# A change to a kernel

A Trainium2 kernel in Tile for eight cores. Each change is traced through the code before it is run; then its result is given, and at the end why.

## The inputs

From the reference program:

~~~python
D_MODEL = 1024
BATCH = 1
SEQ = 256
DEPTH = 1
CONV_DIM = D_MODEL
CONV_WIDTH = 3
N_HEADS = 16
HEAD_DIM = 64
ATTN_DIM = N_HEADS * HEAD_DIM
MOBA_BLOCK = 256
TOP_BLOCKS = 3
Q_CHUNK = 32
ROPE_THETA = 10000.0
IN_PROJ_DIM = 3 * CONV_DIM + 3 * ATTN_DIM + 2 * D_MODEL
N_EXPERTS = 32
TOP_K = 4
D_FF = D_MODEL
SWIGLU_LIMIT = 7.0
SWIGLU_ALPHA = 1.702
MOE_BLOCK = 128
EPS = 1e-5
kernel_name = "hybrid_gated_conv_moba_moe_block"
_drawn_inputs = setup_float32
def setup_float32(seed: int = 0) -> dict:
    key = jax.random.key(0)
    ks = jax.random.split(key, 16)
    f32 = jnp.float32
    nrm = lambda k, shape, fan_in: jax.random.normal(k, shape, f32) * (fan_in ** -0.5)
    return {
        "x": jax.random.normal(ks[0], (BATCH, SEQ, D_MODEL), f32),
        "norm_mix_g": 1.0 + 0.02 * jax.random.normal(ks[1], (D_MODEL,), f32),
        "w_in": nrm(ks[2], (D_MODEL, IN_PROJ_DIM), D_MODEL),
        "conv_w": nrm(ks[3], (CONV_WIDTH, CONV_DIM), CONV_WIDTH),
        "w_conv_out": nrm(ks[4], (CONV_DIM, D_MODEL), CONV_DIM),
        "w_attn_out": nrm(ks[5], (ATTN_DIM, D_MODEL), ATTN_DIM),
        "w_out": nrm(ks[6], (D_MODEL, D_MODEL), D_MODEL),
        "norm_ffn_g": 1.0 + 0.02 * jax.random.normal(ks[7], (D_MODEL,), f32),
        "router_w": nrm(ks[8], (D_MODEL, N_EXPERTS), D_MODEL),
        "router_b": 0.01 * jax.random.normal(ks[9], (N_EXPERTS,), f32),
        "w_gate_up": nrm(ks[10], (N_EXPERTS, D_MODEL, 2 * D_FF), D_MODEL),
        "b_gate_up": 0.02 * jax.random.normal(ks[11], (N_EXPERTS, 2 * D_FF), f32),
        "w_down": nrm(ks[12], (N_EXPERTS, D_FF, D_MODEL), D_FF),
        "b_down": 0.02 * jax.random.normal(ks[13], (N_EXPERTS, D_MODEL), f32),
        "norm_final_g": 1.0 + 0.02 * jax.random.normal(ks[14], (D_MODEL,), f32),
    }
def setup_float32(seed=0):
    import zlib
    import numpy as np
    out = dict(_drawn_inputs(seed))
    spreads = {}
    factors = {'b_gate_up': 5.658, 'b_down': 6.434, 'norm_final_g': 2.879}
    for name, (base, spread) in spreads.items():
        noise = np.random.default_rng([zlib.crc32(name.encode()), seed]).standard_normal(out[name].shape)
        drawn = base * np.exp(spread * noise) if base else spread * noise
        out[name] = __import__('jax').numpy.asarray(drawn.astype(out[name].dtype))
    for name, factor in factors.items():
        out[name] = (out[name] * factor).astype(out[name].dtype)
    return out
def setup_inputs():
    return {k: jnp.asarray(v).astype(jnp.bfloat16) for k, v in setup_float32(0).items()}
~~~

## The kernel

This version passes the check below. Lines that stand in the diff are not repeated here, as marked.

~~~python
import numpy as np
import ml_dtypes
import concourse.bass as bass
from concourse import mybir
BF = mybir.dt.bfloat16
F16 = mybir.dt.float16
F32 = mybir.dt.float32
AF = mybir.ActivationFunctionType
ALU = mybir.AluOpType
AX = mybir.AxisListType
GROUPS = [list(range(8))]
EPS = 1e-5
CAP = 64
RING = 56
DEPTH = 4
NGU = 64
NPIECE = 96
def input_shard_spec():
    sh = ("core_a", "core_b", "hbm")
    return {
        "w_in": (None, sh),
        "conv_w": (None, sh),
        "w_conv_out": (None, sh),
        "w_attn_out": (None, sh),
        "w_out": (sh, None),
        "w_gate_up": (sh, None, None),
        "b_gate_up": (sh, None),
        "w_down": (sh, None, None),
        "b_down": (sh, None),
    }
def _constants():
    p = np.arange(128)
    ident = np.eye(128)
    mask = np.where(p[None, :] <= p[:, None], 0.0, -1e30)
    cbf = np.concatenate([ident, mask, ident / 8], axis=1).astype(ml_dtypes.bfloat16)
    inv = (np.float32(10000.0) ** (-(np.arange(32, dtype=np.float32)) / np.float32(32))).astype(np.float32)
    ang = np.arange(256, dtype=np.float32)[None, :] * inv[p % 32][:, None]
    rot = np.zeros((128, 128))
    for m in range(128):
        if m % 64 < 32:
            rot[m + 32, m] = -1.0
        else:
            rot[m - 32, m] = 1.0
    crope = np.concatenate([rot, np.cos(ang), np.sin(ang)], axis=1).astype(np.float16)
    lower = (p[:, None] < p[None, :]).astype(np.float32)
    z = np.zeros((128, 240))
    z[p, 112 + p % 16] = 1.0
    iota = np.broadcast_to(np.arange(CAP), (128, CAP))
    m16 = (p[:, None] % 16 == p[None, :] % 16).astype(np.float32)
    c16 = np.concatenate([ident, lower, m16, z, iota], axis=1).astype(np.float16)
    blk = np.zeros((16, 1024 + 4 * CAP + 128))
    for c in range(16):
        blk[c, c * 64 : (c + 1) * 64] = 1.0
    for e in range(4):
        blk[e, 1024 + e * CAP : 1024 + (e + 1) * CAP] = 2.0
    for j in range(8):
        blk[j, 1280 + j * 16 : 1280 + (j + 1) * 16] = 1.0
    return cbf, crope, c16, blk.astype(np.float16)
def kernel(tc, ins, outs):
    nc = tc.nc
    out = outs[0]
    cbf_np, crope_np, c16_np, blk_np = _constants()
    cbf_d = nc.inline_tensor(cbf_np, "cbf_d")
    crope_d = nc.inline_tensor(crope_np, "crope_d")
    c16_d = nc.inline_tensor(c16_np, "c16_d")
    blk_d = nc.inline_tensor(blk_np, "blk_d")
    pid_v = nc.vector.partition_id()
    with (
        tc.sbuf_pool(name="wring", bufs=RING) as wpool,
        tc.sbuf_pool(name="keep", bufs=1) as keep,
    ):
        wdma = []
        def weight_piece(n):
            if n < NGU:
                e, k, half = n // 16, (n // 2) % 8, n % 2
                t = wpool.tile([128, 1024], BF, tag="w", name=f"wgu{n}")
                src = ins["w_gate_up"][e].rearrange("(p k) f -> p k f", k=8)[:, k, half * 1024 : (half + 1) * 1024]
            else:
                m = n - NGU
                cb, e, half = m // 8, (m // 2) % 4, m % 2
                t = wpool.tile([128, 4, 256], BF, tag="w", name=f"wd{n}")
                src = ins["w_down"][e].rearrange("(c p) f -> p c f", p=128)[
                    :, half * 4 : half * 4 + 4, cb * 256 : (cb + 1) * 256
                ]
            d = nc.sync.dma_start(out=t[:], in_=src)
            if len(wdma) >= DEPTH:
                tc.add_manual_dep(
                    d.ins,
                    wdma[-DEPTH].ins.name,
                    mybir.DependencyInfo(mybir.DependencyClass.Sync, mybir.DependencyReason.DATA),
                    reason="bounded queue",
                )
            wdma.append(d)
            return t
        pieces = {}
# ... lines 96 to 108 stand in the diff
        c16 = keep.tile([128, 128 * 3 + 240 + CAP], F16, name="c16")
        m32 = keep.tile([128, 128], F32, name="m32")
        blk = keep.tile([16, 1024 + 4 * CAP + 128], F16, name="blk")
        bgu = keep.tile([16, 4, 128], BF, name="bgu")
        bdn = keep.tile([4, 1024], BF, name="bdn")
        grow = keep.tile([8, 2, 128], BF, name="grow")
        gfb = keep.tile([128, 2, 128], F32, name="gfb")
        ones16 = keep.tile([128, 128], F16, name="ones16")
        ident16, lower16, m16c = c16[:, 0:128], c16[:, 128:256], c16[:, 256:384]
        zsel = c16[:, 384:624]
        iota16 = c16[:, 624 : 624 + CAP]
        nc.vector.memset(ones16[:], 1.0)
        epst = keep.tile([128, 1], F32, name="epst")
        dummy = keep.tile([128, 1], F32, name="dummy")
        nc.vector.memset(epst[:], EPS)
        nc.scalar.activation(out=dummy[:], in_=epst[:], func=AF.Sqrt)
        def rsqrt_mean(dst, src):
            nc.scalar.activation(out=dst, in_=src, func=AF.Sqrt, scale=1.0 / 1024, bias=epst[:])
            nc.vector.reciprocal(dst, dst)
        def preload(func, after):
            nc.scalar.activation(out=dummy[:], in_=after, func=func, scale=0.0, bias=epst[:])
# ... lines 130 to 135 stand in the diff
            X = [A.tile([128, 1024], BF, name=f"X{t}") for t in range(2)]
            for t in range(2):
# ... lines 138 to 154 stand in the diff
                nc.sync.dma_start(out=w[:], in_=ins[nm].rearrange("(p r) c -> p r c", r=8))
                WO[nm] = w
# ... lines 157 to 212 stand in the diff
                nc.tensor.matmul(
                    zp[c // 2][:, c % 2, :],
                    lhsT=win[k][:, c * 128 : (c + 1) * 128],
                    rhs=xT[k][:],
                    start=(k == 0 and c % 2 == 0),
                    stop=(k == 7 and c % 2 == 1),
                )
            for k in range(6):
                for c in range(8):
                    zmm(k, c)
            for c in range(8):
                for k in (6, 7):
                    zmm(k, c)
                if c % 2 == 1:
                    i = c // 2
                    if i % 2 == 0:
# ... lines 229 to 236 stand in the diff
            U = A.tile([128, 258], F32, name="U")
            nc.vector.memset(U[:, 0:2], 0.0)
            qz = A.tile([128, 2, 256], F16, name="qz")
# ... lines 240 to 260 stand in the diff
            nc.vector.tensor_tensor(out=r2[:], in0=Zr[:], in1=sinb, op=ALU.mult)
            kT = A.tile([128, 256], F16, name="kT")
            for h in range(2):
                sl = slice(64 * h, 64 * h + 64)
# ... lines 265 to 274 stand in the diff
            )
# ... lines 276 to 349 stand in the diff
                Yb.append(y)
            mt = [A.tile([128, 256], F32, name=f"mt{b}") for b in range(2)]
            nc.vector.tensor_mul(mt[0][:], SG[:, 0, :], Yb[0][:])
            nc.vector.tensor_mul(mt[1][:], SG[:, 1, :], Yb[1][:])
# ... lines 354 to 360 stand in the diff
                    dps[t, f] = psum(f"d{t}{f}", [128, 512])
                    nc.tensor.matmul(
                        dps[t, f][:], lhsT=ident8, rhs=X[t][:, f * 512 : (f + 1) * 512], start=True, stop=False
                    )
            for t in range(2):
                for f in range(2):
                    fs = slice(f * 512, (f + 1) * 512)
                    nc.tensor.matmul(
                        dps[t, f][:], lhsT=m16[:, t * 128 : (t + 1) * 128], rhs=wout[:, fs], start=False, stop=True
                    )
                    if f == 0:
                        nc.vector.tensor_copy(PD[:, t, fs], dps[t, f][:])
# ... lines 373 to 379 stand in the diff
                    F[:],
                    lhsT=zsel[:, 112 - 16 * j : 240 - 16 * j],
                    rhs=RX[:, :, j * 128 : (j + 1) * 128],
                    start=(j == 0),
                    stop=(j == 7),
                )
            sf = A.tile([128, 2], F32, name="sf")
            jf = A.tile([128, 2, 128], F32, tag="y0", name="jf")
            nc.scalar.activation(out=jf[:, 0, :], in_=F[:, 0, :], func=AF.Square, accum_out=sf[:, 0:1])
            nc.scalar.activation(out=jf[:, 1, :], in_=F[:, 1, :], func=AF.Square, accum_out=sf[:, 1:2])
            nc.vector.tensor_copy(h32[:], F[:])
            sfp = psum("sfp", [128, 2])
            nc.tensor.matmul(sfp[:], lhsT=m32[:], rhs=sf[:], start=True, stop=True)
# ... lines 393 to 421 stand in the diff
            ex = A.tile([16, 2, 32], F32, name="ex")
            sw = A.tile([16, 2], F32, name="sw")
            W = A.tile([16, 2, 32], F32, name="W")
            for t in range(2):
                nc.vector.max(out=m8[:, t, :], in_=L[:, t, :])
            nc.vector.tensor_scalar_mul(nm[:], m8[:, :, 0], -1.0)
            for t in range(2):
                nc.scalar.activation(out=ex[:, t, :], in_=L[:, t, :], func=AF.Exp, bias=nm[:, t : t + 1])
                nc.vector.tensor_scalar(
                    out=mk[:, t, :], in0=L[:, t, :], scalar1=m8[:, t, 3:4], scalar2=None, op0=ALU.is_ge
                )
            for t in range(2):
                nc.vector.scalar_tensor_tensor(
                    out=ex[:, t, :],
                    in0=ex[:, t, :],
                    scalar=1.0,
                    in1=mk[:, t, :],
                    op0=ALU.mult,
                    op1=ALU.mult,
                    accum_out=sw[:, t : t + 1],
                )
# ... lines 443 to 455 stand in the diff
            wloc = WA[:, :, bass.ds(pid_v * 4, 4)]
            nc.vector.tensor_scalar(out=ml[:], in0=wloc, scalar1=0.0, scalar2=None, op0=ALU.is_gt)
            nc.vector.tensor_scalar_mul(wl[:], wloc, 0.5)
            pos = psum("pos", [128, 2, 4])
            nc.tensor.matmul(pos[:, 0, :], lhsT=lower16, rhs=ml[:, 0, :], start=True, stop=True)
            nc.tensor.matmul(pos[:, 1, :], lhsT=lower16, rhs=ml[:, 1, :], start=True, stop=False)
            nc.tensor.matmul(pos[:, 1, :], lhsT=ones16[:], rhs=ml[:, 0, :], start=False, stop=True)
            pm = A.tile([128, 2, 4], F32, name="pm")
            nc.vector.tensor_scalar(
                out=pm[:], in0=ml[:], scalar1=-4096.0, scalar2=4096.0, op0=ALU.mult, op1=ALU.add
            )
            nc.vector.tensor_add(pm[:], pm[:], pos[:])
            OH = [A.tile([128, 4, CAP], F16, name=f"OH{t}") for t in range(2)]
            OHW = A.tile([128, 2, 4, CAP], F16, tag="y1", name="OHW")
            for t in range(2):
                nc.vector.tensor_tensor(
                    out=OH[t][:],
                    in0=pm[:, t, :].unsqueeze(2).to_broadcast([128, 4, CAP]),
                    in1=iota16.unsqueeze(1).to_broadcast([128, 4, CAP]),
                    op=ALU.is_equal,
                )
            for t in range(2):
                nc.gpsimd.tensor_tensor(
                    out=OHW[:, t, :, :],
                    in0=OH[t][:],
                    in1=wl[:, t, :].unsqueeze(2).to_broadcast([128, 4, CAP]),
                    op=ALU.mult,
                )
            for k in range(8):
                xs = psum(f"xs{k}", [128, 4 * CAP])
                for t in range(2):
                    nc.tensor.matmul(
                        xs[:],
                        lhsT=HA[t][:, k::8],
                        rhs=OH[t][:].rearrange("p e s -> p (e s)"),
                        start=(t == 0),
                        stop=(t == 1),
                    )
                if k % 2 == 0:
                    nc.vector.tensor_copy(xsT[:, k, :], xs[:])
                else:
                    nc.scalar.copy(xsT[:, k, :], xs[:])
            for e in range(4):
                st = psum(f"st{e}", [CAP, 256], F16)
                for t in range(2):
                    nc.tensor.transpose(st[:, t * 128 : (t + 1) * 128], OHW[:, t, e, :], ident16)
                nc.scalar.copy(SelW[:, e, :], st[:])
        with (
            tc.sbuf_pool(name="ph2", bufs=2, reuse_waits="tile") as B,
            tc.psum_pool(name="ps2", bufs=1) as PS,
        ):
            aTs = []
            for e in range(4):
                G = PS.tile([128, 8, CAP], F32, tag="g", bufs=2, name=f"G{e}")
                Up = PS.tile([128, 8, CAP], F32, tag="u", bufs=2, name=f"U{e}")
                for half, dst in enumerate((G, Up)):
                    nc.tensor.matmul(
                        dst[:].rearrange("p c s -> p (c s)"),
                        lhsT=bgu[:, e, :],
                        rhs=blk[:, half * 512 : (half + 1) * 512],
                        start=True,
                        stop=False,
                    )
                for k in range(8):
                    for half, dst in enumerate((G, Up)):
                        w = pieces[e * 16 + 2 * k + half]
                        for c in range(8):
                            nc.tensor.matmul(
                                dst[:, c, :],
                                lhsT=w[:, c * 128 : (c + 1) * 128],
                                rhs=xsT[:, k, e * CAP : (e + 1) * CAP],
                                start=False,
                                stop=(k == 7 and c == 7),
                            )
                issue(RING + 16 * e, RING + 16 * (e + 1))
                g = B.tile([128, 8, CAP], F32, tag="g", name=f"g{e}")
                th = B.tile([128, 8, CAP], F32, tag="th", name=f"th{e}")
                u = B.tile([128, 8, CAP], F32, tag="u", name=f"u{e}")
                aT = B.tile([128, 8, CAP], F16, tag="aT", bufs=4, name=f"aT{e}")
                nc.vector.tensor_scalar_min(g[:], G[:], 7.0)
                nc.scalar.activation(out=th[:], in_=g[:], func=AF.Tanh, scale=0.851)
                nc.vector.tensor_scalar(out=u[:], in0=Up[:], scalar1=7.0, scalar2=-7.0, op0=ALU.min, op1=ALU.max)
                nc.vector.scalar_tensor_tensor(
                    out=g[:], in0=th[:], scalar=1.0, in1=g[:], op0=ALU.add, op1=ALU.mult
                )
                nc.vector.scalar_tensor_tensor(
                    out=aT[:], in0=u[:], scalar=1.0, in1=g[:], op0=ALU.add, op1=ALU.mult
                )
                aTs.append(aT)
            preload(AF.Sqrt, aTs[3][:, 0, 0:1])
            h16 = B.tile([128, 2, 128], F16, name="h16", bufs=1)
# ... lines 547 to 555 stand in the diff
                        lhsT=blk[0:4, 1024 + e * CAP : 1024 + (e + 1) * CAP],
                        rhs=bdn[:, cb * 256 : (cb + 1) * 256],
                        start=True,
                        stop=False,
                    )
                    for c in range(8):
                        w = pieces[NGU + cb * 8 + e * 2 + c // 4]
                        nc.tensor.matmul(
                            Yp[:], lhsT=aTs[e][:, c, :], rhs=w[:, c % 4, :], start=False, stop=(c == 7)
                        )
                    y16 = B.tile([CAP, 256], F16, tag="y16", name=f"y{cb}{e}")
                    if e % 2 == 0:
# ... lines 568 to 611 stand in the diff
~~~

## The check

Each version is built for the chip and then run in the instruction-level simulator with its race detector on. The run must end, and the outputs must be finite and agree with the reference within bounds. A version can fail by a data race, a semaphore race, a deadlock, NaN or inf, wrong values, a read of memory that it has not written, or a refusal by the build. The simulator fills memory that was never written with NaN and refuses most reads of bytes that still belong to an earlier tile. Tile gives a tile its slot at its first write; tiles of one tag take their slots in the order in which the code first writes them, while other ready work may be reordered; a deadlock over slots is found when the kernel is built.

## Change 1, to the kernel above

~~~diff
--- before.py
+++ after.py
@@ -96,13 +96,16 @@
         def issue(n0, n1):
             for n in range(n0, min(n1, NPIECE)):
                 pieces[n] = weight_piece(n)
-        def exchange(*specs):
-            with tc.collective(replica_groups=GROUPS, shared_outs=[s[0] for s in specs], sems=1) as cc:
-                inc = 0
-                for dst, src, kw in specs:
-                    inc += cc.remote_dma_broadcast_einops(dst, src, remote_sem=cc.sems[0], **kw)
-                cc.wait_inc(cc.sems[0], inc, acquire=[s[0] for s in specs])
+        def send(cc, sem, *specs):
+            inc = 0
+            for dst, src, kw in specs:
+                inc += cc.remote_dma_broadcast_einops(dst, src, remote_sem=cc.sems[sem], **kw)
+            cc.wait_inc(cc.sems[sem], inc, acquire=[s[0] for s in specs])
         HA = [keep.tile([128, 1024], F16, name=f"HA{t}") for t in range(2)]
+        ZR = keep.tile([128, 8, 256], F16, name="ZR")
+        PAA = keep.tile([128, 8, 2, 256], F16, name="PAA")
+        RX = keep.tile([128, 2, 1024], F16, name="RX")
+        WA = keep.tile([128, 2, 32], F32, name="WA")
         h32 = keep.tile([128, 2, 128], F32, name="h32")
         xsT = keep.tile([128, 8, 4 * CAP], F16, name="xsT")
         SelW = keep.tile([CAP, 4, 256], F16, name="SelW")
@@ -130,6 +133,11 @@
         with (
             tc.sbuf_pool(name="ph1", bufs=1) as A,
             tc.psum_pool(name="ps1", bufs=8) as PS,
+            tc.collective(
+                replica_groups=GROUPS,
+                shared_outs=[t[:] for t in (ZR, PAA, RX, HA[0], HA[1], WA)],
+                sems=5,
+            ) as cc,
         ):
             def psum(name, shape, dt=F32):
                 return PS.tile(shape, dt, tag="ps", name=name)
@@ -138,17 +146,17 @@
                 nc.sync.dma_start(out=X[t][:], in_=ins["x"][0, t * 128 : (t + 1) * 128, :])
             cbf = A.tile([128, 384], BF, name="cbf")
             ident_bf, mask_bf, ident8 = cbf[:, 0:128], cbf[:, 128:256], cbf[:, 256:384]
-            nc.scalar.dma_start(out=cbf[:], in_=cbf_d[:, :])
             gmix_b = A.tile([128, 8], BF, name="gmix_b")
-            nc.scalar.dma_start(out=gmix_b[:], in_=ins["norm_mix_g"].rearrange("(p k) -> p k", k=8))
+            nc.sync.dma_start(out=c16[:], in_=c16_d[:, :])
+            nc.sync.dma_start(out=gmix_b[:], in_=ins["norm_mix_g"].rearrange("(p k) -> p k", k=8))
             wins = [A.tile([128, 2, 1024], BF, tag=f"w{i}", name=f"win{i}") for i in range(4)]
             win = [wins[k // 2][:, k % 2, :] for k in range(8)]
             for k in range(8):
                 nc.sync.dma_start(out=win[k], in_=ins["w_in"].rearrange("(p k) f -> p k f", k=8)[:, k, :])
+            nc.sync.dma_start(out=cbf[:], in_=cbf_d[:, :])
             crope = A.tile([128, 640], F16, name="crope")
-            nc.scalar.dma_start(out=crope[:], in_=crope_d[:, :])
+            nc.sync.dma_start(out=crope[:], in_=crope_d[:, :])
             rot16, cos16, sin16 = crope[:, 0:128], crope[:, 128:384], crope[:, 384:640]
-            nc.scalar.dma_start(out=c16[:], in_=c16_d[:, :])
             WO = {}
             for nm in ("w_conv_out", "w_attn_out"):
                 w = A.tile([128, 8, 128], BF, name=nm + "_t")
@@ -157,56 +165,50 @@
             wout = A.tile([128, 1024], BF, name="wout")
             nc.sync.dma_start(out=wout[:], in_=ins["w_out"][:, :])
             cw_b = A.tile([128, 3], BF, name="cw_b")
+            rw_b = A.tile([128, 8, 32], BF, name="rw_b")
+            rb_b = A.tile([1, 32], BF, name="rb_b")
+            nc.gpsimd.dma_start(out=blk[:], in_=blk_d[:, :])
+            for i, nm in enumerate(("norm_ffn_g", "norm_final_g")):
+                nc.gpsimd.dma_start(out=grow[:, i, :], in_=ins[nm].rearrange("(j c) -> j c", j=8))
             nc.gpsimd.dma_start(out=cw_b[:], in_=ins["conv_w"].rearrange("t c -> c t"))
-            rw_b = A.tile([128, 8, 32], BF, name="rw_b")
             nc.gpsimd.dma_start(out=rw_b[:], in_=ins["router_w"].rearrange("(j c) e -> c j e", c=128))
-            rb_b = A.tile([1, 32], BF, name="rb_b")
             nc.gpsimd.dma_start(out=rb_b[:], in_=ins["router_b"].rearrange("(o e) -> o e", o=1))
-            nc.gpsimd.dma_start(out=blk[:], in_=blk_d[:, :])
             nc.gpsimd.dma_start(out=bgu[:], in_=ins["b_gate_up"].rearrange("e (c p) -> c e p", p=128))
             nc.gpsimd.dma_start(out=bdn[:], in_=ins["b_down"][:, :])
-            for i, nm in enumerate(("norm_ffn_g", "norm_final_g")):
-                nc.gpsimd.dma_start(out=grow[:, i, :], in_=ins[nm].rearrange("(j c) -> j c", j=8))
             issue(0, RING)
-            junk = [A.tile([128, 1024], BF, tag=f"j{t}", name=f"junk{t}") for t in range(2)]
-            ss = [A.tile([128, 1], F32, name=f"ss{t}") for t in range(2)]
-            nc.scalar.activation(out=junk[0][:], in_=X[0][:], func=AF.Square, accum_out=ss[0][:])
-            nc.vector.scalar_tensor_tensor(
-                out=junk[1][:], in0=X[1][:], scalar=1.0, in1=X[1][:], op0=ALU.mult, op1=ALU.mult, accum_out=ss[1][:]
-            )
+            junk = [A.tile([128, 512], BF, tag=f"j{h}", name=f"junk{h}") for h in range(2)]
+            xs16 = [A.tile([128, 1024], F16, name=f"xs16{t}") for t in range(2)]
+            rstds = []
+            for t in range(2):
+                sa = A.tile([128, 1], F32, name=f"sa{t}")
+                sd = A.tile([128, 1], F32, name=f"sd{t}")
+                rstd = A.tile([128, 1], F32, name=f"rstd{t}")
+                nc.scalar.activation(out=junk[0][:], in_=X[t][:, 0:512], func=AF.Square, accum_out=sa[:])
+                nc.vector.scalar_tensor_tensor(
+                    out=junk[1][:],
+                    in0=X[t][:, 512:1024],
+                    scalar=1.0,
+                    in1=X[t][:, 512:1024],
+                    op0=ALU.mult,
+                    op1=ALU.mult,
+                    accum_out=sd[:],
+                )
+                nc.vector.tensor_add(sd[:], sd[:], sa[:])
+                rsqrt_mean(rstd[:], sd[:])
+                nc.vector.tensor_scalar_mul(xs16[t][:], X[t][:], rstd[:])
+                rstds.append(rstd)
+            preload(AF.Exp, rstds[1][:])
             gmix = A.tile([128, 8], F32, name="gmix")
             nc.vector.tensor_copy(gmix[:], gmix_b[:])
-            diag = []
-            rstds = []
-            for t in range(2):
-                rstd = A.tile([128, 1], F32, name=f"rstd{t}")
-                rhi = A.tile([128, 1], BF, name=f"rhi{t}")
-                rlo = A.tile([128, 1], F32, name=f"rlo{t}")
-                dg = A.tile([128, 2, 128], BF, name=f"diag{t}")
-                rsqrt_mean(rstd[:], ss[t][:])
-                rstds.append(rstd)
-                nc.vector.tensor_copy(rhi[:], rstd[:])
-                nc.vector.tensor_sub(rlo[:], rstd[:], rhi[:])
-                nc.vector.tensor_scalar_mul(dg[:, 0, :], ident_bf, rstd[:])
-                nc.vector.tensor_scalar_mul(dg[:, 1, :], ident_bf, rlo[:])
-                diag.append(dg)
             xT = [A.tile([128, 256], F16, name=f"xT{k}") for k in range(8)]
             for k in range(8):
-                xp = psum(f"xp{k}", [128, 256])
+                xp = psum(f"xp{k}", [128, 256], F16)
                 for t in range(2):
-                    for h in range(2):
-                        nc.tensor.matmul(
-                            xp[:, t * 128 : (t + 1) * 128],
-                            lhsT=X[t][:, k::8],
-                            rhs=diag[t][:, h, :],
-                            start=(h == 0),
-                            stop=(h == 1),
-                        )
+                    nc.tensor.transpose(xp[:, t * 128 : (t + 1) * 128], xs16[t][:, k::8], ident16)
                 if k % 2 == 0:
                     nc.vector.tensor_scalar_mul(xT[k][:], xp[:], gmix[:, k : k + 1])
                 else:
                     nc.scalar.activation(out=xT[k][:], in_=xp[:], func=AF.Copy, scale=gmix[:, k : k + 1])
-            preload(AF.Exp, rstds[1][:])
             ZS = A.tile([128, 8, 256], F16, name="ZS")
             zp = [psum(f"z{i}", [128, 2, 256]) for i in range(4)]
             def zmm(k, c):
@@ -229,8 +231,7 @@
                         nc.vector.tensor_copy(ZS[:, 2 * i : 2 * i + 2, :], zp[i][:])
                     else:
                         nc.scalar.copy(ZS[:, 2 * i : 2 * i + 2, :], zp[i][:])
-            ZR = A.tile([128, 8, 256], F16, name="ZR")
-            exchange((ZR[:], ZS[:], dict(rearrange="R p S f -> S p R f")))
+            send(cc, 0, (ZR[:], ZS[:], dict(rearrange="R p S f -> S p R f")))
             cw = A.tile([128, 3], F32, name="cw")
             nc.vector.tensor_copy(cw[:], cw_b[:])
             nc.vector.tensor_copy(m32[:], m16c)
@@ -240,21 +241,35 @@
             nc.gpsimd.memset(qz[:], 0.0)
             vz = A.tile([128, 2, 2, 128], F16, name="vz")
             nc.gpsimd.memset(vz[:], 0.0)
-            rw = A.tile([128, 8, 32], F32, name="rw")
-            nc.gpsimd.tensor_copy(rw[:], rw_b[:])
+            oz = A.tile([128, 2, 128], F16, name="oz")
+            nc.gpsimd.memset(oz[:], 0.0)
+            for h in range(2):
+                nc.gpsimd.memset(oz[:, h, 64 * h : 64 * h + 64], 1.0)
             rb = A.tile([1, 32], F32, name="rb")
             nc.vector.tensor_copy(rb[:], rb_b[:])
             one32 = A.tile([1, 16], F32, name="one32")
             nc.vector.memset(one32[:], 1.0)
             id32 = A.tile([128, 128], F32, name="id32")
-            nc.vector.tensor_copy(id32[:], ident_bf)
+            nc.vector.tensor_copy(id32[:], ident16)
             gp = psum("gp", [128, 2, 128])
             nc.tensor.matmul(gp[:], lhsT=blk[0:8, 1280:1408], rhs=grow[:], start=True, stop=True)
             nc.scalar.copy(gfb[:], gp[:])
+            gtp = psum("gtp", [128, 8])
+            nc.tensor.matmul(gtp[:], lhsT=grow[:, 0, :], rhs=ident_bf[0:8, 0:8], start=True, stop=True)
+            gt = A.tile([128, 8], F32, name="gt")
+            nc.scalar.copy(gt[:], gtp[:])
+            rw = A.tile([128, 8, 32], F32, name="rw")
+            nc.gpsimd.tensor_tensor(
+                out=rw[:], in0=rw_b[:], in1=gt[:].unsqueeze(2).to_broadcast([128, 8, 32]), op=ALU.mult
+            )
+            rbp = psum("rbp", [16, 32])
+            nc.tensor.matmul(rbp[:], lhsT=one32[:], rhs=rb[:], start=True, stop=True)
+            rbb = A.tile([16, 32], F32, name="rbb")
+            nc.scalar.copy(rbb[:], rbp[:])
             Zr = psum("Zr", [128, 2, 256])
             nc.tensor.matmul(Zr[:], lhsT=rot16, rhs=ZR[:, 3:5, :], start=True, stop=True)
-            r1 = A.tile([128, 2, 256], F32, name="r1")
-            r2 = A.tile([128, 2, 256], F32, name="r2")
+            r1 = A.tile([128, 2, 256], F16, name="r1")
+            r2 = A.tile([128, 2, 256], F16, name="r2")
             cosb = cos16.unsqueeze(1).to_broadcast([128, 2, 256])
             sinb = sin16.unsqueeze(1).to_broadcast([128, 2, 256])
             nc.vector.tensor_tensor(out=r1[:], in0=ZR[:, 3:5, :], in1=cosb, op=ALU.mult)
@@ -265,10 +280,51 @@
                 nc.vector.tensor_add(qz[sl, h, :], r1[sl, 0, :], r2[sl, 0, :])
             nc.vector.tensor_add(kT[:], r1[:, 1, :], r2[:, 1, :])
             nc.gpsimd.tensor_mul(U[:, 2:258], ZR[:, 1, :], ZR[:, 2, :])
+            vp = psum("vp", [128, 2, 128], F16)
+            for t in range(2):
+                nc.tensor.transpose(vp[:, t, :], ZR[:, 5, t * 128 : (t + 1) * 128], ident16)
+            for h in range(2):
+                sl = slice(64 * h, 64 * h + 64)
+                nc.scalar.copy(vz[:, h, :, sl], vp[:, :, sl])
+            mx = A.tile([128, 2, 2], F32, name="mx")
+            nb = A.tile([128, 2, 2], F32, name="nb")
+            Pe = [A.tile([128, 384], F16, name=f"Pe{h}") for h in range(2)]
+            PT = [A.tile([128, 384], F16, name=f"PT{h}") for h in range(2)]
+            segs = (slice(0, 128), slice(128, 384))
+            S = []
+            for h in range(2):
+                s = psum(f"S{h}", [128, 384])
+                nc.tensor.matmul(s[:, 0:128], lhsT=qz[:, h, 0:128], rhs=kT[:, 0:128], start=True, stop=False)
+                nc.tensor.matmul(s[:, 0:128], lhsT=ident_bf, rhs=mask_bf, start=False, stop=True)
+                nc.tensor.matmul(s[:, 128:384], lhsT=qz[:, h, 128:256], rhs=kT[:, 0:256], start=True, stop=False)
+                nc.tensor.matmul(s[:, 256:384], lhsT=ident_bf, rhs=mask_bf, start=False, stop=True)
+                S.append(s)
+            for h in range(2):
+                for c in range(2):
+                    nc.vector.reduce_max(out=mx[:, h, c : c + 1], in_=S[h][:, segs[c]], axis=AX.X)
+                nc.vector.tensor_scalar_mul(nb[:, h, :], mx[:, h, :], -0.125)
+                for c in range(2):
+                    nc.scalar.activation(
+                        out=Pe[h][:, segs[c]], in_=S[h][:, segs[c]], func=AF.Exp, scale=0.125, bias=nb[:, h, c : c + 1]
+                    )
+            for h in range(2):
+                pt = psum(f"pt{h}", [128, 384], F16)
+                for b in range(3):
+                    nc.tensor.transpose(pt[:, b * 128 : (b + 1) * 128], Pe[h][:, b * 128 : (b + 1) * 128], ident16)
+                if h == 0:
+                    nc.vector.tensor_copy(PT[h][:], pt[:])
+                else:
+                    nc.scalar.copy(PT[h][:], pt[:])
+            AT = psum("AT", [128, 256])
+            SU = psum("SU", [128, 256])
+            for h in range(2):
+                for dst, wt in ((AT, lambda c: vz[:, h, c, :]), (SU, lambda c: oz[:, h, :])):
+                    nc.tensor.matmul(dst[:], lhsT=wt(0), rhs=PT[h][:, 0:256], start=(h == 0), stop=False)
+                    nc.tensor.matmul(dst[:, 128:256], lhsT=wt(1), rhs=PT[h][:, 256:384], start=False, stop=(h == 1))
             y0 = A.tile([128, 256], F32, tag="y0", name="y0")
             y1 = A.tile([128, 256], F32, tag="y1", name="y1")
             y2 = A.tile([128, 256], F32, name="y2")
-            p16 = A.tile([128, 256], F16, name="p16")
+            pa16 = A.tile([128, 2, 256], F16, name="pa16")
             nc.vector.tensor_scalar_mul(y0[:], U[:, 2:258], cw[:, 2:3])
             nc.vector.scalar_tensor_tensor(
                 out=y1[:], in0=U[:, 1:257], scalar=cw[:, 1:2], in1=y0[:], op0=ALU.mult, op1=ALU.add
@@ -276,74 +332,18 @@
             nc.vector.scalar_tensor_tensor(
                 out=y2[:], in0=U[:, 0:256], scalar=cw[:, 0:1], in1=y1[:], op0=ALU.mult, op1=ALU.add
             )
-            nc.vector.tensor_mul(p16[:], y2[:], ZR[:, 0, :])
-            PA = A.tile([128, 8, 256], F16, tag="w0", name="PA")
-            AA = A.tile([128, 8, 256], F16, tag="w1", name="AA")
-            agkw = dict(repeat="R (q r) f -> S (R q) r f", sizes=dict(q=16))
-            exchange((PA[:], p16[:], agkw))
-            vp = psum("vp", [128, 2, 128], F16)
-            for t in range(2):
-                nc.tensor.transpose(vp[:, t, :], ZR[:, 5, t * 128 : (t + 1) * 128], ident16)
-            for h in range(2):
-                sl = slice(64 * h, 64 * h + 64)
-                nc.scalar.copy(vz[:, h, :, sl], vp[:, :, sl])
-            mx = A.tile([128, 4], F32, name="mx")
-            nb = A.tile([128, 4], F32, name="nb")
-            sm = A.tile([128, 4], F32, name="sm")
-            ri = A.tile([128, 4], F32, name="ri")
-            Pe = [A.tile([128, 384], F32, name=f"Pe{h}") for h in range(2)]
-            Pn = [A.tile([128, 384], F16, name=f"Pn{h}") for h in range(2)]
-            PT = [A.tile([128, 384], F16, name=f"PT{h}") for h in range(2)]
-            S = []
-            segs = (slice(0, 128), slice(128, 384))
-            for h in range(2):
-                s = psum(f"S{h}", [128, 384])
-                nc.tensor.matmul(s[:, 0:128], lhsT=qz[:, h, 0:128], rhs=kT[:, 0:128], start=True, stop=False)
-                nc.tensor.matmul(s[:, 0:128], lhsT=ident_bf, rhs=mask_bf, start=False, stop=True)
-                nc.tensor.matmul(s[:, 128:384], lhsT=qz[:, h, 128:256], rhs=kT[:, 0:256], start=True, stop=False)
-                nc.tensor.matmul(s[:, 256:384], lhsT=ident_bf, rhs=mask_bf, start=False, stop=True)
-                S.append(s)
-                for c in range(2):
-                    nc.vector.reduce_max(out=mx[:, 2 * h + c : 2 * h + c + 1], in_=s[:, segs[c]], axis=AX.X)
-            nc.vector.tensor_scalar_mul(nb[:], mx[:], -0.125)
-            for h in range(2):
-                for c in range(2):
-                    i = 2 * h + c
-                    nc.scalar.activation(
-                        out=Pe[h][:, segs[c]],
-                        in_=S[h][:, segs[c]],
-                        func=AF.Exp,
-                        scale=0.125,
-                        bias=nb[:, i : i + 1],
-                        accum_out=sm[:, i : i + 1],
-                    )
-            nc.vector.reciprocal(ri[:], sm[:])
-            for h in range(2):
-                for c in range(2):
-                    i = 2 * h + c
-                    nc.vector.tensor_scalar_mul(Pn[h][:, segs[c]], Pe[h][:, segs[c]], ri[:, i : i + 1])
-                pt = psum(f"pt{h}", [128, 384], F16)
-                for b in range(3):
-                    nc.tensor.transpose(pt[:, b * 128 : (b + 1) * 128], Pn[h][:, b * 128 : (b + 1) * 128], ident16)
-                if h == 0:
-                    nc.vector.tensor_copy(PT[h][:], pt[:])
-                else:
-                    nc.scalar.copy(PT[h][:], pt[:])
-            AT = psum("AT", [128, 256])
-            nc.tensor.matmul(AT[:], lhsT=vz[:, 0, 0, :], rhs=PT[0][:, 0:256], start=True, stop=False)
-            nc.tensor.matmul(AT[:, 128:256], lhsT=vz[:, 0, 1, :], rhs=PT[0][:, 256:384], start=False, stop=False)
-            nc.tensor.matmul(AT[:], lhsT=vz[:, 1, 0, :], rhs=PT[1][:, 0:256], start=False, stop=False)
-            nc.tensor.matmul(AT[:, 128:256], lhsT=vz[:, 1, 1, :], rhs=PT[1][:, 256:384], start=False, stop=True)
-            a16 = A.tile([128, 256], F16, name="a16")
-            nc.vector.tensor_copy(a16[:], AT[:])
-            preload(AF.Sqrt, a16[:, 0:1])
-            exchange((AA[:], a16[:], agkw))
+            nc.vector.tensor_mul(pa16[:, 0, :], y2[:], ZR[:, 0, :])
+            sr = A.tile([128, 256], F32, name="sr")
+            nc.vector.reciprocal(sr[:], SU[:])
+            nc.vector.tensor_mul(pa16[:, 1, :], AT[:], sr[:])
+            preload(AF.Sqrt, pa16[:, 1, 0:1])
+            send(cc, 1, (PAA[:], pa16[:], dict(repeat="R (q r) b f -> S (R q) r b f", sizes=dict(q=16))))
             SG = A.tile([128, 2, 256], F32, tag="j0", name="SG")
             SH = A.tile([128, 2, 256], F32, tag="j1", name="SH")
             nc.scalar.activation(out=SH[:], in_=ZR[:, 6:8, :], func=AF.Tanh, scale=0.5)
             nc.gpsimd.tensor_scalar(out=SG[:], in0=SH[:], scalar1=0.5, scalar2=0.5, op0=ALU.mult, op1=ALU.add)
             Yb = []
-            for b, (nm, src) in enumerate((("w_conv_out", PA), ("w_attn_out", AA))):
+            for b, (nm, src) in enumerate((("w_conv_out", PAA[:, :, 0, :]), ("w_attn_out", PAA[:, :, 1, :]))):
                 y = psum(f"Y{b}", [128, 256])
                 for r in range(8):
                     nc.tensor.matmul(y[:], lhsT=WO[nm][:, r, :], rhs=src[:, r, :], start=(r == 0), stop=(r == 7))
@@ -354,7 +354,6 @@
             m16 = A.tile([128, 256], F16, name="m16")
             nc.vector.tensor_add(m16[:], mt[0][:], mt[1][:])
             PD = A.tile([128, 2, 1024], F16, tag="w2", name="PD")
-            RX = A.tile([128, 2, 1024], F16, tag="w3", name="RX")
             dps = {}
             for t in range(2):
                 for f in range(2):
@@ -373,7 +372,7 @@
                     else:
                         nc.scalar.copy(PD[:, t, fs], dps[t, f][:])
             a2akw = dict(rearrange="R (S q) t f -> S (R q) t f")
-            exchange((RX[:], PD[:], a2akw))
+            send(cc, 2, (RX[:], PD[:], a2akw))
             F = psum("F", [128, 2, 128])
             for j in range(8):
                 nc.tensor.matmul(
@@ -393,29 +392,30 @@
             rf = A.tile([128, 2], F32, name="rf")
             rsqrt_mean(rf[:], sfp[:])
             preload(AF.Exp, rf[:, 0:1])
-            hn = [A.tile([128, 128], F32, name=f"hn{t}") for t in range(2)]
             hn16 = A.tile([128, 2, 128], F16, name="hn16")
+            for t in range(2):
+                nc.vector.scalar_tensor_tensor(
+                    out=hn16[:, t, :], in0=h32[:, t, :], scalar=rf[:, t : t + 1], in1=gfb[:, 0, :], op0=ALU.mult, op1=ALU.mult
+                )
+            gkw = dict(repeat="R (j q) c -> S (R q) (j c)", sizes=dict(q=16))
+            send(cc, 3, *[(HA[t][:], hn16[:, t, :], gkw) for t in range(2)])
             hTp = psum("hTp", [128, 2, 128])
             hT = [A.tile([128, 128], F32, name=f"hT{t}") for t in range(2)]
-            for t in range(2):
-                nc.vector.scalar_tensor_tensor(
-                    out=hn[t][:], in0=h32[:, t, :], scalar=rf[:, t : t + 1], in1=gfb[:, 0, :], op0=ALU.mult, op1=ALU.mult
-                )
-                nc.tensor.transpose(hTp[:, t, :], hn[t][:], id32[:])
-                nc.scalar.copy(hn16[:, t, :], hn[t][:])
-            for t in range(2):
-                nc.vector.tensor_copy(hT[t][:], hTp[:, t, :])
-            gkw = dict(repeat="R (j q) c -> S (R q) (j c)", sizes=dict(q=16))
-            exchange(*[(HA[t][:], hn16[:, t, :], gkw) for t in range(2)])
             LP = psum("LP", [16, 2, 32])
-            for t in range(2):
-                nc.tensor.matmul(LP[:, t, :], lhsT=one32[:], rhs=rb[:], start=True, stop=False)
+            L = A.tile([16, 2, 32], F32, name="L")
+            for t in range(2):
+                nc.tensor.transpose(hTp[:, t, :], h32[:, t, :], id32[:])
+            nc.vector.tensor_copy(hT[0][:], hTp[:, 0, :])
+            nc.scalar.copy(hT[1][:], hTp[:, 1, :])
+            for t in range(2):
                 for j in range(8):
                     nc.tensor.matmul(
-                        LP[:, t, :], lhsT=hT[t][:, j * 16 : (j + 1) * 16], rhs=rw[:, j, :], start=False, stop=(j == 7)
+                        LP[:, t, :], lhsT=hT[t][:, j * 16 : (j + 1) * 16], rhs=rw[:, j, :], start=(j == 0), stop=(j == 7)
                     )
-            L = A.tile([16, 2, 32], F32, name="L")
-            nc.vector.tensor_copy(L[:], LP[:])
+            for t in range(2):
+                nc.vector.scalar_tensor_tensor(
+                    out=L[:, t, :], in0=LP[:, t, :], scalar=rf[0:16, t : t + 1], in1=rbb[:], op0=ALU.mult, op1=ALU.add
+                )
             m8 = A.tile([16, 2, 8], F32, name="m8")
             nm = A.tile([16, 2], F32, name="nm")
             mk = A.tile([16, 2, 32], F32, name="mk")
@@ -443,13 +443,14 @@
             nc.vector.reciprocal(sw[:], sw[:])
             for t in range(2):
                 nc.vector.tensor_scalar_mul(W[:, t, :], ex[:, t, :], sw[:, t : t + 1])
-            WA = A.tile([128, 2, 32], F32, name="WA")
-            exchange(
+            send(
+                cc,
+                4,
                 (
                     WA[:].rearrange("p t e -> p (t e)"),
                     W[:].rearrange("p t e -> p (t e)"),
                     dict(repeat="R q f -> S (R q) f"),
-                )
+                ),
             )
             ml = A.tile([128, 2, 4], F16, name="ml")
             wl = A.tile([128, 2, 4], F32, name="wl")
@@ -547,9 +548,15 @@
             nc.gpsimd.tensor_copy(h16[:], h32[:])
             F = PS.tile([128, 2, 128], F32, tag="g", bufs=2, name="Fo")
             nc.tensor.matmul(F[:], lhsT=ident16, rhs=h16[:], start=True, stop=False)
-            for cb in range(4):
-                accs = [PS.tile([128, 256], F32, tag=f"acc{t}", name=f"acc{cb}{t}") for t in range(2)]
-                for e in range(4):
+            RC = [[B.tile([128, 256], F16, bufs=1, name=f"RC{cb}{t}") for t in range(2)] for cb in range(4)]
+            FR = [B.tile([128, 1024], BF, name=f"FR{t}", bufs=1) for t in range(2)]
+            with tc.collective(
+                replica_groups=GROUPS,
+                shared_outs=[t[:] for r in RC for t in r] + [t[:] for t in FR],
+                sems=6,
+            ) as cc:
+                accs, y16s = {}, {}
+                def down(cb, e):
                     Yp = PS.tile([CAP, 256], F32, tag="y", bufs=2, name=f"Yp{cb}{e}")
                     nc.tensor.matmul(
                         Yp[:],
@@ -568,44 +575,60 @@
                         nc.scalar.copy(y16[:], Yp[:])
                     else:
                         nc.vector.tensor_copy(y16[:], Yp[:])
+                    y16s[cb, e] = y16
+                def combine(cb, e):
+                    if e == 0:
+                        accs[cb] = [PS.tile([128, 256], F32, tag=f"acc{t}", name=f"acc{cb}{t}") for t in range(2)]
                     for t in range(2):
                         nc.tensor.matmul(
-                            accs[t][:],
+                            accs[cb][t][:],
                             lhsT=SelW[:, e, t * 128 : (t + 1) * 128],
-                            rhs=y16[:],
+                            rhs=y16s[cb, e][:],
                             start=(e == 0),
                             stop=(e == 3),
                         )
-                PO = [B.tile([128, 256], F16, tag=f"PO{t}", name=f"PO{cb}{t}") for t in range(2)]
-                RC = [B.tile([128, 256], F16, tag=f"RC{t}", name=f"RC{cb}{t}") for t in range(2)]
-                nc.vector.tensor_copy(PO[0][:], accs[0][:])
-                nc.scalar.copy(PO[1][:], accs[1][:])
-                exchange(*[(RC[t][:], PO[t][:], dict(rearrange="R (S q) f -> S (R q) f")) for t in range(2)])
+                    if e == 3:
+                        PO = [B.tile([128, 256], F16, tag=f"PO{t}", name=f"PO{cb}{t}") for t in range(2)]
+                        nc.vector.tensor_copy(PO[0][:], accs[cb][0][:])
+                        nc.scalar.copy(PO[1][:], accs[cb][1][:])
+                        send(cc, cb, *[(RC[cb][t][:], PO[t][:], dict(rearrange="R (S q) f -> S (R q) f")) for t in range(2)])
+                def total(cb):
+                    for t in range(2):
+                        for jj in range(2):
+                            j = 2 * cb + jj
+                            nc.tensor.matmul(
+                                F[:, t, :],
+                                lhsT=zsel[:, 112 - 16 * j : 240 - 16 * j],
+                                rhs=RC[cb][t][:, jj * 128 : (jj + 1) * 128],
+                                start=False,
+                                stop=(j == 7 and t == 1),
+                            )
+                steps = [(cb, e) for cb in range(4) for e in range(4)]
+                for i, (cb, e) in enumerate(steps):
+                    down(cb, e)
+                    if i > 0:
+                        combine(*steps[i - 1])
+                    if e == 3 and cb > 0:
+                        total(cb - 1)
+                combine(3, 3)
+                total(3)
+                sf = B.tile([128, 2], F32, name="sf")
+                jf = [B.tile([128, 128], F32, name=f"jf{t}") for t in range(2)]
+                Fg = B.tile([128, 2, 128], F32, name="Fg")
                 for t in range(2):
-                    for jj in range(2):
-                        j = 2 * cb + jj
-                        nc.tensor.matmul(
-                            F[:, t, :],
-                            lhsT=zsel[:, 112 - 16 * j : 240 - 16 * j],
-                            rhs=RC[t][:, jj * 128 : (jj + 1) * 128],
-                            start=False,
-                            stop=(j == 7 and t == 1),
-                        )
-            sf = B.tile([128, 2], F32, name="sf")
-            jf = B.tile([128, 2, 128], F32, name="jf")
-            for t in range(2):
-                nc.scalar.activation(out=jf[:, t, :], in_=F[:, t, :], func=AF.Square, accum_out=sf[:, t : t + 1])
-            sfp = PS.tile([128, 2], F32, tag="u", bufs=2, name="sfpo")
-            nc.tensor.matmul(sfp[:], lhsT=m32[:], rhs=sf[:], start=True, stop=True)
-            rf = B.tile([128, 2], F32, name="rf")
-            rsqrt_mean(rf[:], sfp[:])
-            of = [B.tile([128, 128], BF, name=f"of{t}") for t in range(2)]
-            FR = [B.tile([128, 1024], BF, name=f"FR{t}", bufs=1) for t in range(2)]
-            for t in range(2):
-                nc.vector.scalar_tensor_tensor(
-                    out=of[t][:], in0=F[:, t, :], scalar=rf[:, t : t + 1], in1=gfb[:, 1, :], op0=ALU.mult, op1=ALU.mult
-                )
-            exchange(*[(FR[t][:], of[t][:], gkw) for t in range(2)])
-            for t in range(2):
-                eng = nc.sync if t == 0 else nc.scalar
-                eng.dma_start(out=out[0, t * 128 : (t + 1) * 128, :], in_=FR[t][:])
+                    nc.scalar.activation(out=jf[t][:], in_=F[:, t, :], func=AF.Square, accum_out=sf[:, t : t + 1])
+                nc.vector.tensor_tensor(
+                    out=Fg[:], in0=F[:], in1=gfb[:, 1, :].unsqueeze(1).to_broadcast([128, 2, 128]), op=ALU.mult
+                )
+                sfp = PS.tile([128, 2], F32, tag="u", bufs=2, name="sfpo")
+                nc.tensor.matmul(sfp[:], lhsT=m32[:], rhs=sf[:], start=True, stop=True)
+                rf = B.tile([128, 2], F32, name="rf")
+                rsqrt_mean(rf[:], sfp[:])
+                of = [B.tile([128, 128], BF, name=f"of{t}") for t in range(2)]
+                nc.vector.tensor_scalar_mul(of[0][:], Fg[:, 0, :], rf[:, 0:1])
+                nc.scalar.activation(out=of[1][:], in_=Fg[:, 1, :], func=AF.Copy, scale=rf[:, 1:2])
+                for t in range(2):
+                    send(cc, 4 + t, (FR[t][:], of[t][:], gkw))
+                for t in range(2):
+                    eng = nc.sync if t == 0 else nc.scalar
+                    eng.dma_start(out=out[0, t * 128 : (t + 1) * 128, :], in_=FR[t][:])
~~~

### Trace

1. Hunks, in diff order.
 - `exchange` becomes `send(cc, sem, ...)`. `ZR`, `PAA`, `RX` and `WA` are declared in `keep`.
 - One `tc.collective` with `sems=5` spans phase 1.
 - Constant loads move from the scalar queue to sync. The gpsimd loads are reordered.
 - The norm uses `xs16` and F16 transposes in place of `diag` matmuls.
 - `oz`, `gt`, `rbb` are new. `r1` and `r2` become F16.
 - Attention moves up, with F16 `Pe` and a row-sum matmul `SU`. `PAA` carries both branches.
 - `RX` leaves tag `w3`, and `PA`/`AA` leave `w0`/`w1`.
 - The router takes `h32` and applies `rf` afterwards. `WA` leaves `A`.
 - Phase 2 has a six-semaphore collective, eight `RC` tiles with `bufs=1`, pipelined `down`/`combine`/`total`, and a split final send.

2. Semaphores: can two waits meet each other's increments? Phase 1 uses indices 0, 1, 2, 3, 4, once each, with `sems=5`. Phase 2 uses `send(cc, cb, ...)` for 0..3 and `4 + t` for 4, 5, with `sems=6`. Each wait target `inc` counts only its own specs. Every index is used once in its collective, so within one collective no increment from a second exchange reaches a wait.

3. Norm and transposes. `xs16[t]` is written by `tensor_scalar_mul(xs16[t][:], X[t][:], rstd[:])` before `nc.tensor.transpose(xp[...], xs16[t][:, k::8], ident16)`. `c16` is loaded by sync before that. Each F16 transpose has 128 elements starting at byte 0 or 256, so the pairs are aligned words. `sa` and `sd` are distinct for each `t`; `junk` is rewritten in order.

4. Router. `gtp` contracts 8 partitions: `grow[:, 0, :]` against `ident_bf[0:8, 0:8]` gives gt[c, j], so `rw` is g times the weight. gpsimd reads `rw_b` and `gt`, both SBUF. `LP` for t=0 runs j=0..7 and is closed before t=1 sets `start`; the Trainium skill on PSUM says the start clears bits and not data, so t=0 keeps its values. `rf[0:16, t]` is per token q, because `m32` sums over p % 16. The bias `rbb` is added after scaling, which is algebraically the same.

5. Attention sums. `Pe` lies within [0, 1]. `PT[h][:, 0:256]` holds key block 0 for both query blocks, and 256:384 holds key block 1 for query block 1. `SU` uses `oz[:, h, :]`, ones only in columns 64h..64h+63, so each output row gets its head's sum. `AT` and `SU` are separate tiles of the `ps` tag and so do not share a bank; start is set only on h=0, c=0. The lambda reads `h` in the same trip. `pa16[:, 1, :]` takes `AT` from PSUM and `sr` from SBUF: one PSUM input.

6. Phase 2 pipeline. Trip i=0: `down(0,0)`. i=1: `down(0,1)`, `combine(0,0)`. i=7: `down(1,3)`, `combine(1,2)`, `total(0)`. i=4 runs `combine(0,3)`, which sends cb 0. Last: `combine(3,3)`, `total(3)`. `y16` has two slots: the third is first written after `combine` of the first has been written, so no slot cycle appears. PSUM tags g 2, u 2, y 2, acc0 1, acc1 1 are eight banks. Each `RC` tile is written once.

7. Space: does phase 1 still fit, now that 16 KiB has moved to `keep` while `w0`, `w1`, `w3` remain at 4096 each? Bytes per partition, padded to 32.
 - `wring`: 56 × 2048 = 114688.
 - `keep`: HA 4096, ZR 4096, PAA 8192, RX 4096, WA 256, h32 1024, xsT 4096, SelW 2048, c16 1376, m32 512, blk 2816, bgu 1024, bdn 2048, grow 512, gfb 1024, ones16 256, two scalars 64: 37536.

8. `ph1`, printed tiles.
 - X 4096, cbf 768, gmix_b 32, w0–w3 16384, crope 1280, WO 4096, wout 2048, cw_b/rw_b/rb_b 608: 29312.
 - j0 and j1, still 2048 each because of `SG` and `SH`: 33408. xs16 4096: 37504. Norm scalars and gmix 224, xT 4096, ZS 4096: 45920.
 - cw 32, U 1056, qz 1024, vz 1024, oz 512, rb 128, one32 64, id32 512: 50272. gt 32, rw 1024, rbb 128, r1 and r2 2048, kT 512, mx and nb 64: 54080.
 - Pe 1536, PT 1536, y0/y1/y2 3072, pa16 1024, sr 1024, mt 2048, m16 512: 64832.
 - sf, rf 64, hn16 512, hT 1024, L to W 1152, ml/wl/pm 96, OH 1024: 68704.

9. Sum: 114688 + 37536 + 68704 = 220928. The Trainium skill on SBUF gives 224 KiB active less 16 KiB of DMA-descriptor scratch, about 208 KiB, or 212992. The total is 7936 over.

10. Is the count consistent with the passing code? There `keep` lacks 16640 bytes: 20896. `ph1` gains ZR 4096, WA 256, diag 1024, rhi/rlo about 128, F32 r1/r2 2048, wider Pe 1536, Pn 1536 and hn 1024. It loses xs16 4096, oz 512, sr 1024 and about 160 more; p16 plus a16 equal pa16. That is about 74560, total about 210144. It fits under 212992 with under 3 KiB spare, and `RING = 56` with hand-shared tags agrees with such a ceiling: 64 slots would not fit. The growth of about 10.8 KB is not met by any smaller `RING`.

11. Could tags be shared without being named? `X0` and `X1` are live together in a `bufs=1` pool with only `name`, so each name is a slot. The kernel writes `tag="j0"` and `tag="w2"` explicitly to share. Nothing printed lets `keep` overlap `ph1`.

12. Weighing: dataflow, flags, semaphores and pipeline close. The space total is met first, when the build places the pools, before any instruction runs. Its uncertainty is the exact ceiling of the builder. The forecast is a refusal for lack of SBUF space.

Verdict before the run: the build refuses it (chance of passing: 32 in 100).

### Result

The version was refused by the build.

~~~text
ValueError: Not enough space for pool "ph1" with 67.09375 kb per partition, max_allocated=0 in MemoryType.SB. There was 59.1875 kb per partition left
Pool allocated at kernel.py:156
~~~

## Trying a fix

Steps 7 to 9 found this fault. Step 8's 68704 bytes are exactly the message's 67.09375 kb for `ph1`; 59.1875 kb were left, so 8096 bytes must go. Named tags supply it: `ZS` can take `w0`, and `r1`, `r2`, then `mt`, can take the vacated `w1` and `w3`.

~~~diff
--- before.py
+++ after.py
@@ -210,5 +210,5 @@
                 else:
                     nc.scalar.activation(out=xT[k][:], in_=xp[:], func=AF.Copy, scale=gmix[:, k : k + 1])
-            ZS = A.tile([128, 8, 256], F16, name="ZS")
+            ZS = A.tile([128, 8, 256], F16, tag="w0", name="ZS")
             zp = [psum(f"z{i}", [128, 2, 256]) for i in range(4)]
             def zmm(k, c):
@@ -269,6 +269,6 @@
             Zr = psum("Zr", [128, 2, 256])
             nc.tensor.matmul(Zr[:], lhsT=rot16, rhs=ZR[:, 3:5, :], start=True, stop=True)
-            r1 = A.tile([128, 2, 256], F16, name="r1")
-            r2 = A.tile([128, 2, 256], F16, name="r2")
+            r1 = A.tile([128, 2, 256], F16, tag="w1", name="r1")
+            r2 = A.tile([128, 2, 256], F16, tag="w3", name="r2")
             cosb = cos16.unsqueeze(1).to_broadcast([128, 2, 256])
             sinb = sin16.unsqueeze(1).to_broadcast([128, 2, 256])
@@ -349,5 +349,5 @@
                     nc.tensor.matmul(y[:], lhsT=WO[nm][:, r, :], rhs=src[:, r, :], start=(r == 0), stop=(r == 7))
                 Yb.append(y)
-            mt = [A.tile([128, 256], F32, name=f"mt{b}") for b in range(2)]
+            mt = [A.tile([128, 256], F32, tag=f"w{1 + 2 * b}", name=f"mt{b}") for b in range(2)]
             nc.vector.tensor_mul(mt[0][:], SG[:, 0, :], Yb[0][:])
             nc.vector.tensor_mul(mt[1][:], SG[:, 1, :], Yb[1][:])
~~~

The tags save 4096 + 2048 + 2048 = 8192 bytes, leaving `ph1` at 60512 of 60608. `w0` is last read at k=1, before the first copy into `ZS`; `r1` and `r2` follow every `zmm` and end at `kT`, before `mt`. Each slot wait therefore points backwards, so no cycle arises. The margin is only 96 bytes, and a race or wrong value that the refusal hid remains possible in so large a change. Chance of passing: 77 in 100.

The patched version passed the check.

The run confirms that `ph1` now fits and that the tag changes raise no slot cycle, race or wrong value; the patched version was not run on a chip. The patch cures the fault: 8192 bytes leave the footprint, and every receive buffer, send and semaphore of the change stays. The new slot waits follow the order in which the code already uses the data. The three tag edits were tested only together.

## Why change 1 failed

The rule is that pools alive together must fit side by side, and that in a `bufs=1` pool whose tiles are placed by tag alone, only a shared tag lets a later tile of that pool take a dead tile's bytes. It comes from the build's refusal and the code's tags.

Before the change `tag="w0"`, `tag="w1"` and `tag="w3"` put `PA`, `AA` and `RX` in the dead `win` slots, at no cost. `PAA` and `RX` now lie in `keep`, and nothing took over those slots.

On a chip. The build refuses this version, so no program exists and nothing reaches a chip.

The trace in hindsight. The forecast was right. Steps 7 to 9 decided it, and the pool total of step 8 is exact.

Step 9 is off in one number: "The total is 7936 over" should be 8096. The step took its ceiling of 212992 from the Trainium skill's page on SBUF, which gives about 208 KiB as usable. With `wring` and `keep` as counted, the message implies 212832; the printed lines do not name the other 160 bytes.

Step 10's byte totals hold: 210144 for the passing code and 10784 of growth, with 2688 bytes spare under the message's ceiling. Its remark that the growth "is not met by any smaller `RING`" is false as arithmetic: each slot is 2048 bytes, so four fewer slots would free 8192, more than the shortfall. No run tried that.

The result settles the doubt in step 12 about the builder's exact ceiling. The pass of the patched version bears out that step's other reading, that dataflow, flags, semaphores and pipeline close.

To carry over. When a change moves receive buffers from tagged slots of a phase pool into a pool that outlives it, count the lost sharing as new bytes and add up every pool alive together in bytes, since a kernel sized to the limit may have under 3 KiB to spare.
